# A change to a kernel

A Trainium2 kernel in raw Bass. Each change is traced through the code before it is run; then its result is given, and at the end why.

## The inputs

From the reference program:

~~~python
D_MODEL = 1024
BATCH = 1
SEQ = 256
DEPTH = 1
DEC_BATCH = 8
DEC_SEQ = 4
PAST_LEN = 2048
PAGE_SIZE = 128
ML_H = 4
ML_DK = 128
ML_DV = 128
ML_W = ML_H * ML_DV
MLSTM_CHUNK = 64
GD_H = 4
GD_DK = 128
GD_DV = 128
GD_W = GD_H * GD_DV
GD_CONV_CH = 2 * GD_H * GD_DK + GD_W
CONV_W = 4
GDN_CHUNK = 64
XA_H = 4
XA_DH = 128
XA_W = XA_H * XA_DH
MEM_LEN = 256
N_GROUPS = 4
EXPERTS_PER_GROUP = 4
N_EXPERTS = N_GROUPS * EXPERTS_PER_GROUP
TOP_K_IN_GROUP = 2
D_EXPERT = 512
EPS = 1e-6
IN_SIZES = (ML_H * ML_DK, ML_H * ML_DK, ML_W, ML_H, ML_H, ML_W,
            GD_CONV_CH, GD_H, GD_H, GD_W,
            XA_W,
            D_MODEL, D_MODEL, D_MODEL)
N_IN = sum(IN_SIZES)
kernel_name = 'hybrid_mlstm_gdn_memxattn_hmoe_step'
~~~

The reference program's inputs, by name, type and shape:

~~~text
x_prompt: float32 [1, 256, 1024]
x_sample: float32 [8, 4, 1024]
mem_prompt: float32 [1, 256, 1024]
cache_mem_k: float32 [1, 8, 256, 4, 128]
cache_mem_v: float32 [1, 8, 256, 4, 128]
state_mlstm_C: float32 [1, 8, 4, 128, 128]
state_mlstm_n: float32 [1, 8, 4, 128]
state_mlstm_m: float32 [1, 8, 4]
state_gdn_S: float32 [1, 8, 4, 128, 128]
state_gdn_conv: float32 [1, 8, 3, 1536]
norm_mix: float32 [1, 1024]
w_in: float32 [1, 1024, 7696]
b_igate: float32 [1, 4]
b_fgate: float32 [1, 4]
mlstm_norm: float32 [1, 512]
conv_w: float32 [1, 4, 1536]
a_log: float32 [1, 4]
dt_bias: float32 [1, 4]
gdn_norm: float32 [1, 128]
mem_norm: float32 [1, 1024]
w_mem_kv: float32 [1, 1024, 1024]
w_br_mlstm: float32 [1, 512, 1024]
w_br_gdn: float32 [1, 512, 1024]
w_br_xattn: float32 [1, 512, 1024]
w_out: float32 [1, 1024, 1024]
norm_ffn: float32 [1, 1024]
w_router_group: float32 [1, 1024, 4]
b_router_group: float32 [1, 4]
w_router_expert: float32 [1, 1024, 16]
b_router_expert: float32 [1, 16]
w_exp_gate: float32 [1, 16, 1024, 512]
w_exp_up: float32 [1, 16, 1024, 512]
w_exp_down: float32 [1, 16, 512, 1024]
final_norm: float32 [1024]
~~~

## The kernel

This version passes the check below. Parts that the changes do not touch are left out, as marked.

~~~python
from contextlib import ExitStack
import numpy as np
import concourse.bass as bass
from concourse import mybir
F32 = mybir.dt.float32
I32 = mybir.dt.int32
ALU = mybir.AluOpType
ACT = mybir.ActivationFunctionType
AX = mybir.AxisListType
D = 1024
KD = D // 128
SEQ, NB, DS = 256, 8, 4
# ... lines 13 to 15 left out
H, DH = 4, 128
# ... lines 17 to 25 left out
G, EG = 4, 4
E = G * EG
# ... lines 28 to 30 left out
RING, UNIT = 6, 4096
# ... lines 32 to 80 left out
def build(nc, a, out):
# ... lines 82 to 84 left out
    def sem(name):
        return ctx.enter_context(nc.semaphore(name))
    ring = sb("ring", 128, RING, UNIT)
    cst = sb("cst", 128, C_N)
    ones = sb("ones", 128, 128)
    hT = sb("hT", 128, KD, T)
    brT = [sb(f"brT{j}", 128, H, T) for j in range(3)]
    small = sb("small", 128, SMALL)
    arena = sb("arena", 128, ARENA)
    flag = ctx.enter_context(nc.sbuf_tensor("flag", [1, 1], I32))
    PS = ctx.enter_context(nc.psum_tensor("PS", [128, 8, 512], F32))
    ident = cst[:, C_ID:C_ID + 128]
    at = [0]
    def tiny(*shape):
        n = int(np.prod(shape[1:]))
        v = small[0:shape[0], at[0]:at[0] + n]
        at[0] += n
        assert at[0] <= SMALL
        if len(shape) == 3:
            v = v.rearrange("p (a b) -> p a b", b=shape[2])
        if len(shape) == 4:
            v = v.rearrange("p (a b c) -> p a b c", b=shape[2], c=shape[3])
        return v
    def place(start, *shape):
        n = int(np.prod(shape[1:]))
        assert start + n <= ARENA, (start, shape)
        v = arena[0:shape[0], start:start + n]
        if len(shape) == 3:
            v = v.rearrange("p (a b) -> p a b", b=shape[2])
        if len(shape) == 4:
            v = v.rearrange("p (a b c) -> p a b c", b=shape[2], c=shape[3])
        return v, start + n
    NV = 3 * KD + H + 1 + NB * H
    vecT = tiny(128, NV)
    tailT = tiny(128, NCT, HIST * (NB + 1))
    V_MIX, V_MEM, V_ML, V_GD, V_FFN = 0, KD, 2 * KD, 2 * KD + H, 2 * KD + H + 1
    V_N0 = V_FFN + KD
    cwT = tiny(128, NCT, NB * HIST + CW)
    ss = tiny(128, 5)
    rstd = tiny(128, 5)
    gffn = tiny(128, KD)
    bias4 = tiny(H, 5)
    brb = tiny(128, 20)
    m0 = tiny(H, NB)
    dec = tiny(128, H, NCH)
    gl = tiny(128, H, NCH)
    cols = tiny(128, 3, 8, H)
    hs4 = tiny(128, 12, H)
    nst = tiny(128, NB * H + H)
    rst = tiny(128, 3)
    negmax = tiny(128, H)
    psumx = tiny(128, H)
    COL_RS, COL_W, COL_IW, COL_EN, COL_G, COL_B, COL_EG, COL_KD = range(8)
# ... lines 138 to 143 stand in the diff
        return full[b], n + 1
    def bank_of(name):
        return PS[:, uses[name][0], :]
    def freed(name):
        return free[uses[name][0]]
    dve_step, act_step = sem("dve_step"), sem("act_step")
    steps = {"dve": 0, "act": 0}
    def dstep(ins):
        steps["dve"] += 1
        ins.then_inc(dve_step, 1)
        nc.vector.wait_ge(dve_step, steps["dve"])
    def astep(ins):
        steps["act"] += 1
        ins.then_inc(act_step, 1)
        nc.scalar.wait_ge(act_step, steps["act"])
    S = {}
    def sg(name):
        if name not in S:
            S[name] = sem(name)
        return S[name]
    def taken(name):
        b, n = uses[name]
        return free[b], n + 1
    def lv(t, k):
        return LEVELS * t + k
    def spare(start, *shape):
        n = int(np.prod(shape[1:]))
        assert start + n <= (RING - RING0) * UNIT
        v = ring[0:shape[0], RING0:RING, :].rearrange("p a b -> p (a b)")[:, start:start + n]
        if len(shape) == 3:
            v = v.rearrange("p (a b) -> p a b", b=shape[2])
        if len(shape) == 4:
            v = v.rearrange("p (a b c) -> p a b c", b=shape[2], c=shape[3])
        return v, start + n
    KT, p = place(0, 128, H, MEM)
    memv, p = place(p, 128, 2, W)
    A0 = p
    xin, p = place(5828, 128, 5, D)
    memT, p = place(p, 128, KD, MEM)
    junk, p = place(p, 128, D)
    wg, p = place(p, 128, KD, 16)
    vrow, p = place(p, NV, 128)
    crow, p = place(p, NB * HIST + CW, CCH)
    memk, p = place(p, 128, 2, W)
    cin, p = place(A0, 128, NCT, HIST + SEQ)
    cis, p = place(p, 128, NCT, NB * (HIST + DS))
    B0 = p
    q_t, p = place(p, 128, 3, W)
# ... lines 192 to 219 left out
    Cs, _ = spare((RING - RING0) * UNIT - H * NB * DA, 128, H, NB, DA)
# ... lines 221 to 226 left out
    mixT, _ = place(M0, 128, KD, T)
# ... lines 228 to 272 left out
    xrows = nc.dram_tensor("moe_in", (E * SLOTS, D), F32, kind="Internal").ap()
    zrows = nc.dram_tensor("moe_out", (E * SLOTS, D), F32, kind="Internal").ap()
# ... lines 275 to 279 left out
    hg, p = place(M0, 128, KD, 4 * SLOTS)
# ... lines 281 to 312 left out
    wr = tiny(128, KD, 20)
# ... lines 314 to 334 left out
    units.append(("kvK", cols_of(a["w_mem_kv"][0], 0)))
    units.append(("kvV", cols_of(a["w_mem_kv"][0], W)))
    for name, o in (("q", O_Q), ("k", O_K), ("v", O_V), ("mo", O_MO), ("g0", O_GQKV), ("g1", O_GQKV + W),
                    ("g2", O_GQKV + 2 * W), ("xq", O_XQ), ("gout", O_GOUT)):
        units.append((name, cols_of(w_in, o)))
    for kind, j, n in (("br", 0, 0), ("gate", 0, 0), ("gate", 0, 1), ("gate", 2, 0), ("br", 2, 0), ("gate", 2, 1),
                       ("gate", 1, 0), ("gate", 1, 1), ("br", 1, 0)):
        if kind == "br":
            w = a[("w_br_mlstm", "w_br_gdn", "w_br_xattn")[j]][0]
            units.append((("br", j), w.rearrange("(c p) n -> p c n", p=128)))
        else:
            units.append((("gate", j, n), cols_of(w_in, O_GATE + j * D + n * 512)))
    for n in range(2):
        units.append((("out", n), cols_of(a["w_out"][0], n * 512)))
    NU = len(units)
    unit_no = {name: n for n, (name, _) in enumerate(units)}
    unit_last = {}
    def unit_ready(name):
        n = unit_no[name]
        return ring_full[n % RING0], 16 * (n // RING0 + 1)
    def unit(name):
        return ring[:, unit_no[name] % RING0, :]
    GROUP = [("xT", j, (5, 6, 7, 5)[j]) for j in range(4)] + [("gu", e, e % 2) for e in range(4)]
    GROUP += [("aT", e, 2) for e in range(4)] + [("dn", j, 3 + j % 2) for j in range(4)]
    g_uses, g_count = {}, [0] * 8
    for kind, j, b in GROUP:
        g_uses[(kind, j)] = (b, g_count[b])
        g_count[b] += 1
    g_base = [0] * 8
    G_PAIRS = [("gu", 0), ("gu", 1), ("gu", 2), ("gu", 3), ("d", 0), ("d", 1)]
    Z_SIGNALS = (16 * G, 16 * (G - 1))
    PAIR_SLOTS = [6, 4, 2, 0]
    NPAIR = len(PAIR_SLOTS)
    slot_before = [max((n for n in range(NU) if n % RING0 == s_), default=-1) if s_ < RING0 else -1
                   for s_ in range(8)]
    def pair_no(kind, e, g):
        return 6 * g + G_PAIRS.index(("gu", e) if kind in "gu" else ("d", e // 2))
    def gslot(kind, e, g):
        return PAIR_SLOTS[pair_no(kind, e, g) % NPAIR] + ((kind == "u") if kind in "gu" else e % 2)
    def gunits(s_):
        if s_ < RING:
            return ring[:, s_:s_ + 2, :]
        return arena[:, 0:2 * PAIR_STEP].rearrange("p (a b) -> p a b", a=2)[:, :, 0:UNIT]
    def gunit(kind, e, g):
        s_ = gslot(kind, e, g)
        return ring[:, s_, :] if s_ < RING else arena[:, (s_ - RING) * PAIR_STEP:(s_ - RING) * PAIR_STEP + UNIT]
    def pair_rows(rows, pr_, g):
        r = SLOTS * (EG * g + 2 * pr_)
        return rows[r:r + 2 * SLOTS, :]
    def z_written(pr_, p, g):
        return sg(f"z_out{pr_}"), Z_SIGNALS[pr_] * p + 16 * g
    def gready(kind, e, p, g):
# ... lines 387 to 392 stand in the diff
    def gfilled(kind, j, p, g):
        b, n = g_order(kind, j, p, g)
        return full[b], n + 1
    def gtaken(kind, j, p, g):
        b, n = g_order(kind, j, p, g)
        return free[b], n
    def moved(kind, j, p, g):
        b, n = g_order(kind, j, p, g)
        return free[b], n + 1
    def gbank(kind, j):
        return PS[:, g_uses[(kind, j)][0], :]
    def gfull(kind, j):
        return full[g_uses[(kind, j)][0]]
    def gfree(kind, j):
        return free[g_uses[(kind, j)][0]]
    FILL = [[[0], [1], [2], [3], [4]], [[5], [6], [7], [], [8]], [[9], [], [10], [11], [], []]]
    PARTS = [(j, nn, t, x) for j in (0, 2) for nn in range(2) for t in range(3) for x in ((0, 1, 2) if t < 2 else (3,))]
    PART_AT = [{"raw": 2, "forms": 2, "KK": 1, "level": 1, "vn": 1, "hb": 1}] * 2 + \
        [{"raw": 2, "forms": 0, "KK": 1, "level": 1, "vn": 0, "hb": 1}]
    block = ctx.enter_context(nc.Block())
    @block.tensor
    def _(pe):
        def use(name, b):
            uses[name] = (b, count[b])
            if count[b]:
                pe.wait_ge(free[b], count[b])
            count[b] += 1
            return PS[:, b, :]
        def turn_rows(j, banks):
            n = NS if j == 2 else 128
            for hf, b in enumerate(banks):
                o = use(("xT", j, hf), b)
                for c in range(4):
                    ins = pe.transpose(o[:, c * n:(c + 1) * n],
                                       xin[0:n, j, 512 * hf + 128 * c:512 * hf + 128 * c + 128],
                                       ident[0:n, 0:n])
                ins.then_inc(full[b], 1)
        pe.wait_ge(sg("id_in"), 16)
        pe.wait_ge(sg("xin3"), 16)
        turn_rows(3, (0, 1))
        pe.wait_ge(sg("vrow_in"), 16 * 6)
        o = use("vec", 6)
        pe.transpose(o[:, 0:NV], vrow, ident[0:NV, 0:NV]).then_inc(full[6], 1)
        pe.wait_ge(sg("xin4"), 16)
        turn_rows(4, (2, 3))
        def samples(o, src, chunks, w, done):
            for k in range(chunks):
                for c in range(4):
                    ins = pe.matmul(o[NS * c:NS * c + NS, 0:128], src[:, k, SEQ:T], w(k)[:, 128 * c:128 * c + 128],
                                    start=(k == 0), stop=(k == chunks - 1))
            ins.then_inc(done, 1)
        def project(name, src, tiles, banks):
            pe.wait_ge(*unit_ready(name))
            for t, b in zip(tiles, banks):
                t0, n = TILES[t]
                o = use((name, t), b)
                if t == 2:
                    samples(o, src, KD, lambda k: unit(name)[:, 512 * k:512 * k + 512], full[b])
                    continue
                for k in range(KD):
                    ins = pe.matmul(o[0:n, :], src[:, k, t0:t0 + n], unit(name)[:, 512 * k:512 * k + 512],
                                    start=(k == 0), stop=(k == KD - 1))
# ... lines 455 to 458 left out
        for k in range(KD):
            if k % 2 == 0:
                pe.wait_ge(*(unit_ready("kvK") if k == 6 else (sg(f"kvK{k // 2}"), 16)))
            for t in range(2):
                ins = pe.matmul(oo[t], memT[:, k, 128 * t:128 * t + 128], unit("kvK")[:, 512 * k:512 * k + 512],
                                start=(k == 0), stop=(k == KD - 1))
                if k == KD - 1:
# ... lines 466 to 488 left out
        for k in range(KD):
            for j in range(4):
                ins = pe.matmul(o[32 * j:32 * j + 4, 0:T], wg[:, k, 4 * j:4 * j + 4], hT[:, k, :],
                                start=(k == 0), stop=(k == KD - 1))
# ... lines 493 to 517 left out
        def turn(name, b, src, n):
            o = use(name, b)
            for h in range(H):
                ins = pe.transpose(o[:, h * n:(h + 1) * n], src[:, 128 * h:128 * h + 128], ident[0:n, 0:n])
            ins.then_inc(full[b], 1)
        def fill(k):
# ... lines 524 to 528 left out
            for kk in range(KD):
                ins = pe.matmul(o[:, 0:T], unit(u)[:, 512 * kk + 128 * c:512 * kk + 128 * c + 128],
                                hT[:, kk, :], start=(kk == 0), stop=(kk == KD - 1))
# ... lines 532 to 711 left out
        def merge_part(j, nn, t, x):
# ... lines 713 to 721 left out
            if x < 2:
                for k in range(4 * x, 4 * x + 4):
                    ins = pe.matmul(PS[:, bg, :], hT[:, k, t0:t0 + n], wg_(k), start=(k == 0), stop=(k == KD - 1))
# ... lines 725 to 733 left out
            if x == 3:
                samples(PS[:, bg, :], hT, KD, wg_, full[bg])
# ... lines 736 to 763 left out
        for t, (t0, n) in enumerate(TILES):
# ... lines 765 to 809 left out
                    ins = pe.matmul(o[0:n, h * n:(h + 1) * n], Xm[0:n, h * n:(h + 1) * n],
                                    Um[0:n, h * n:(h + 1) * n], start=True, stop=True)
                ins.then_inc(full[1], 1)
                part_at(t, "level")
            pe.wait_ge(*taken(("YT", t, nl - 1)))
            pe.wait_ge(sg("gv"), t + 1)
            o = use(("wT", t), 3)
            for h in range(H):
                ins = pe.matmul(o[:, h * n:(h + 1) * n], kbg[0:n, 128 * h:128 * h + 128],
                                Um[0:n, h * n:(h + 1) * n], start=True, stop=True)
            ins.then_inc(full[3], 1)
            pe.wait_ge(*taken(("wT", t)))
            pe.wait_ge(*taken(("QK", t)))
            if t < 2:
                for c in range(2):
                    r = slice(L * c, L * c + L)
                    if t or c:
                        pe.wait_ge(*taken(("So", t, c - 1) if c else ("So", t - 1, 1)))
                    else:
                        pe.wait_ge(sg("S0"), 1)
                    o = use(("vn", t, c), 4)
                    for h in range(H):
                        hc = slice(h * n + L * c, h * n + L * c + L)
                        hv = slice(128 * h, 128 * h + 128)
                        pe.matmul(o[r, hv], Um[0:n, hc], raw[0:n, 2, hv], start=(h == 0), stop=False,
                                  skip_group_check=True)
                        ins = pe.matmul(o[r, hv], kbT[:, hc], Sp[:, hv], start=False, stop=(h == H - 1),
                                        skip_group_check=True)
                    ins.then_inc(full[4], 1)
                    part_at(t, "vn")
                    pe.wait_ge(*taken(("vn", t, c)))
                    o = use(("So", t, c), 0)
                    for h in range(H):
                        hv = slice(128 * h, 128 * h + 128)
                        ins = pe.matmul(o[:, hv], kd[r, hv], vn[r, hv], start=True, stop=True)
                    ins.then_inc(full[0], 1)
                    o = use(("go", t, c), 1)
                    for h in range(H):
                        hc = slice(h * n + L * c, h * n + L * c + L)
                        hv = slice(128 * h, 128 * h + 128)
                        pe.matmul(o[r, hv], qdT[:, hc], Sp[:, hv], start=(h == 0), stop=False,
                                  skip_group_check=True)
                        ins = pe.matmul(o[r, hv], QKT[r, hc], vn[r, hv], start=False, stop=(h == H - 1),
                                        skip_group_check=True)
                    ins.then_inc(full[1], 1)
            else:
                hc = [slice(h * n, (h + 1) * n) for h in range(H)]
                hv = [slice(128 * h, 128 * h + 128) for h in range(H)]
# ... lines 858 to 865 stand in the diff
                              skip_group_check=True)
                for b in range(NB):
                    for h in range(H):
                        ins = pe.matmul(o[hp[h], 0:DH], nwm[:, h, b, :], Ss[h][:, b, :], start=False,
                                        stop=(b == NB - 1), skip_group_check=True)
                ins.then_inc(full[4], 1)
                o = use("go2", 1)
                for b in range(NB):
                    for h in range(H):
                        pe.matmul(o[hp[h], 0:DH], qdm[:, h, b, :], Ss[h][:, b, :], start=(b == 0), stop=False,
                                  skip_group_check=True)
                pe.wait_ge(*taken("vn2"))
                for h in range(H):
                    ins = pe.matmul(o[hp[h], 0:DH], QKT[0:n, hc[h]], vns[:, hv[h]], start=False, stop=True,
                                    skip_group_check=True)
                ins.then_inc(full[1], 1)
            part_at(t, "hb")
            if t < 2:
                turn_raw(t + 1)
            else:
                merge_part(1, 0, 1, 0)
                states_out(0)
                merge_part(1, 0, 1, 1)
            pe.wait_ge(sg("hb"), t + 1)
            turn(("hbT", t), 4, kb[0:n, :], n)
        while parts_done[0] < len(PARTS):
            merge_part(*PARTS[parts_done[0]])
            parts_done[0] += 1
        pe.wait_ge(*taken(("hbT", 2)))
        def turn_mixed(t, hf):
            pe.wait_ge(sg("mixed"), 3 * hf + t + 1)
            t0, n = TILES[t]
            o = use(("mixT", t, hf), hf)
            if t == 2:
                pe.transpose(o[:, 0:128], mixs[:, hf, :], ident).then_inc(full[hf], 1)
                return
            for c in range(4):
                ins = pe.transpose(o[:, c * n:(c + 1) * n],
                                   mixed[0:n, t, 512 * hf + 128 * c:512 * hf + 128 * c + 128],
                                   ident[0:n, 0:n])
            ins.then_inc(full[hf], 1)
        for nn in range(2):
            for t in range(3):
                for x in ((0, 1, 2) if nn else (2,)) if t < 2 else (3,):
                    merge_part(1, nn, t, x)
                if nn == 0:
                    states_out(t + 1)
                if nn == 1:
# ... lines 914 to 926 left out
        def logits(t):
            t0, n = TILES[t]
            for k in range(KD):
                if k % 4 == 0:
                    pe.wait_ge(*taken(("x2T", t, k // 4)))
                ins = pe.matmul(lg[0:n, 20 * t:20 * t + 20], x2T[:, k, t0:t0 + n], wr[:, k, :],
                                start=(k == 0), stop=(k == KD - 1))
# ... lines 934 to 973 left out
        def pick_rows(pr_):
            pe.wait_ge(sg("h2p"), 3)
            pe.wait_ge(sg("pick"), pr_ + 1)
            for hf in range(2):
                pe.wait_ge(*gtaken("xT", 2 * pr_ + hf, 0, 0))
                o = gbank("xT", 2 * pr_ + hf)
                for c in range(4):
                    for t, (t0, n) in enumerate(TILES):
                        ins = pe.matmul(o[:, 128 * c:128 * c + 128],
                                        h2p[0:n, t, 512 * hf + 128 * c:512 * hf + 128 * c + 128],
                                        pick[pr_][0:n, t, :], start=(t == 0), stop=(t == 2))
                ins.then_inc(gfull("xT", 2 * pr_ + hf), 1)
        def turn_slots(pr_, p, g):
            if g == 0 and isinstance(p, int) and pr_ < FIRST_PAIRS:
                pick_rows(pr_)
                return
            pe.wait_ge(*((sg(f"xg{pr_}"), 16 * (3 * p + g)) if g else
                         (sg(f"xf{pr_}"), 16 * (p + (pr_ >= FIRST_PAIRS)))))
            for hf in range(2):
                pe.wait_ge(*gtaken("xT", 2 * pr_ + hf, p, g))
                o = gbank("xT", 2 * pr_ + hf)
                for c in range(4):
                    ins = pe.transpose(o[:, 128 * c:128 * c + 128],
                                       xg[pr_][:, 512 * hf + 128 * c:512 * hf + 128 * c + 128], ident)
                ins.then_inc(gfull("xT", 2 * pr_ + hf), 1)
        def group(p, g):
            if g == 0:
                turn_slots(0, p, 0)
            for e in range(EG):
                gate_up(e, p, g)
                if e == 1 and g == 0:
                    turn_slots(1, p, 0)
                if e == 1 and g < G - 1:
                    turn_slots(0, p, g + 1)
                if e == 2:
                    turn_act(0, p, g)
                    turn_act(1, p, g)
                if e == 3 and g < G - 1:
                    turn_slots(1, p, g + 1)
            turn_act(2, p, g)
            down(0, p, g)
            turn_act(3, p, g)
            down(1, p, g)
        def gate_up(e, p, g):
            pe.wait_ge(*gready("g", e, p, g))
            pe.wait_ge(*gready("u", e, p, g))
            pe.wait_ge(*gtaken("gu", e, p, g))
            o = gbank("gu", e)
            w = gunits(gslot("g", e, g))
# ... lines 1023 to 1028 stand in the diff
                                    start=(k == 0), stop=(k == KD - 1))
            ins.then_inc(gfull("gu", e), 1)
        def turn_act(e, p, g):
            pe.wait_ge(sg("act"), (4 * p + g) * 4 + (e + 1))
            pe.wait_ge(*gtaken("aT", e, p, g))
            o = gbank("aT", e)
            for c in range(2):
                ins = pe.transpose(o[:, 128 * c:128 * c + 128], actb[:, e % 2, 128 * c:128 * c + 128], ident)
            ins.then_inc(gfull("aT", e), 1)
# ... lines 1038 to 1059 stand in the diff
        most = pe.value_load(flag[0:1, 0:1], min_val=0, max_val=T)
        with pe.If(most > SLOTS):
            with pe.Fori(1, PASSES) as p:
                for g in range(G):
                    group(p, g)
    @block.sync
    def _(sp):
        def load_unit(n, name, src):
            sp.dma_start(unit(name).rearrange("p (c n) -> p c n", c=src.shape[1]), src) \
                .then_inc(ring_full[n % RING0], 16)
        sp.dma_start(ident, a["table"][:, C_ID:C_ID + 128]).then_inc(sg("id_in"), 16)
        for j in (3, 4):
            sp.dma_start(xin[:, j, :], a["mem_prompt"][0, 128 * (j - 3):128 * (j - 2), :]).then_inc(sg(f"xin{j}"), 16)
        r = 0
        for x, n in ((a["norm_mix"][0], KD), (a["mem_norm"][0], KD), (a["mlstm_norm"][0], H),
                     (a["gdn_norm"][0], 1), (a["norm_ffn"][0], KD)):
            sp.dma_start(vrow[r:r + n, :], x.rearrange("(r c) -> r c", c=128)).then_inc(sg("vrow_in"), 16)
            r += n
        sp.dma_start(vrow[r:r + NB * H, :],
                     a["state_mlstm_n"][0].rearrange("b h k -> (b h) k")).then_inc(sg("vrow_in"), 16)
        for k in range(0, KD, 2):
            sp.dma_start(unit("kvK")[:, 512 * k:512 * k + 1024].rearrange("p (c n) -> p c n", c=2),
                         units[0][1][:, k:k + 2, :]).then_inc(ring_full[0] if k == 6 else sg(f"kvK{k // 2}"), 16)
        for j, (t0, n) in enumerate(TILES):
            x = a["x_prompt"][0, t0:t0 + n, :] if j < 2 else a["x_sample"].rearrange("b s d -> (b s) d")
            sp.dma_start(xin[0:n, j, :], x).then_inc(sg(f"xin{j}"), 16)
        load_unit(1, *units[1])
        sp.dma_start(cst[:, C_NEGP:C_N], a["table"][:, C_NEGP:C_N]).then_inc(sg("cst_in"), 16)
        sp.dma_start(wg[:, :, 0:8], w_in[:, O_IF:O_IF + 8].rearrange("(c p) n -> p c n", p=128)) \
            .then_inc(sg("wg_in"), 16)
        sp.dma_start(wg[:, :, 8:16], w_in[:, O_GAB:O_GAB + 8].rearrange("(c p) n -> p c n", p=128)) \
            .then_inc(sg("wg_in"), 16)
        zrow = a["table"][:, C_Z:C_Z + D].unsqueeze(1)
        def last_reader(q, p):
            g, j = divmod(q, 6)
            kind, e = G_PAIRS[j]
            return gfilled("gu", e, p, g) if kind == "gu" else gfilled("dn", 2 * e + 1, p, g)
        def load_pair(q, p):
            first = isinstance(p, int)
            g, j = divmod(q, 6)
# ... lines 1100 to 1106 stand in the diff
                sp.wait_ge(sg("Ss_out"), 16 * H)
            elif s_ == 6:
                sp.wait_ge(*filled(("hbT", 2)))
                sp.wait_ge(sg("kv_out"), 32)
# ... lines 1111 to 1127 stand in the diff
                    sp.dma_start(xg[pr_], pair_rows(xrows, pr_, 0)).then_inc(sg(f"xf{pr_}"), 16)
            if q == 6 * G - 1:
                for ex in (2, 3):
                    src = a["w_exp_down"][0, EG * g + ex].rearrange("(c p) n -> p c n", p=128)
                    dst = gunit("d", ex, g).rearrange("p (c n) -> p c n", c=4)
                    sp.dma_start(dst[:, :, 512:1024], src[:, :, 512:1024]) \
                        .then_inc(ring_full[gslot("d", ex, g)], 16)
        def load_pairs(p):
            for q in range(1 if isinstance(p, int) else 0, 6 * G):
                load_pair(q, p)
            for nn in range(2):
                sp.wait_ge(*moved("dn", 2 + nn, p, G - 1))
                sp.dma_start(pair_rows(zrows, 1, G - 1)[:, 512 * nn:512 * nn + 512],
                             outp[1][:, 512 * nn:512 * nn + 512]).then_inc(sg("z_last"), 16)
        for n, (name, src) in enumerate(units[2:], 2):
            if n == NU - 1:
                load_pair(0, 0)
            if n >= RING0:
                sp.wait_ge(*filled(unit_last[units[n - RING0][0]]))
            load_unit(n, name, src)
            if unit_no["gout"] <= n < unit_no["gout"] + 2:
                r = 512 * (n - unit_no["gout"])
                sp.dma_start(xrows[r:r + 512, :].rearrange("(p c) n -> p c n", p=128), bc(zrow, 128, 4, D)) \
                    .then_inc(sg("zeroed"), 16)
        load_pairs(0)
        sp.wait_ge(sg("flag"), 1)
        most = sp.value_load(flag[0:1, 0:1], min_val=0, max_val=T)
        with sp.If(most > SLOTS):
            with sp.Fori(1, PASSES) as p:
                sp.wait_ge(sg("added"), p)
                load_pairs(p)
        for i, t in enumerate(LAST_ORDER):
            t0, n = TILES[t]
            y = out["y_prompt"][0, t0:t0 + n, :] if t < 2 else out["y_sample"].rearrange("b s d -> (b s) d")
            sp.wait_ge(sg("y"), i + 1)
            sp.dma_start(y, x2[0:n, t, :]).then_inc(sg("y_out"), 16)
        sp.wait_ge(sg("y_out"), 48)
    @block.gpsimd
    def _(pool):
        small_in = sg("small_in")
        for dst, src in ((bias4[:, 0:1], a["b_igate"][0]), (bias4[:, 1:2], a["b_fgate"][0]),
                         (bias4[:, 2:3], a["dt_bias"][0]), (bias4[:, 3:4], a["a_log"][0])):
            pool.dma_start(dst, src.rearrange("(n a) -> n a", a=1)).then_inc(small_in, 16)
        pool.dma_start(brb[:, 0:G], a["b_router_group"][0].partition_broadcast(128)).then_inc(small_in, 16)
        pool.dma_start(brb[:, G:20], a["b_router_expert"][0].partition_broadcast(128)).then_inc(small_in, 16)
        pool.dma_start(rset, a["table"][0:H, C_RST:C_RST + T]).then_inc(small_in, 16)
        pool.dma_start(m0, a["state_mlstm_m"][0].rearrange("b h -> h b"), allow_slow_non_contiguous=True) \
            .then_inc(small_in, 16)
        pool.dma_start(gffn, a["norm_ffn"][0].rearrange("(p c) -> p c", c=KD)).then_inc(small_in, 16)
# ... lines 1177 to 1184 left out
            pool.dma_start(out["mem_k"][0, 0, 128 * m:128 * m + 128].rearrange("m h d -> m (h d)"),
                           memk[:, m, :]).then_inc(sg("memk_out"), 16)
            pool.wait_ge(*taken(("kvV", m)))
            pool.dma_start(out["mem_v"][0, 0, 128 * m:128 * m + 128].rearrange("m h d -> m (h d)"),
                           memv[:, m, :]).then_inc(sg("kv_out"), 16)
        pool.dma_start(wr[:, :, 0:G], a["w_router_group"][0].rearrange("(c p) n -> p c n", p=128)) \
            .then_inc(sg("wr_in"), 16)
        pool.dma_start(wr[:, :, G:20], a["w_router_expert"][0].rearrange("(c p) n -> p c n", p=128)) \
            .then_inc(sg("wr_in"), 16)
        pool.wait_ge(sg("rows"), 1)
        pool.dma_start(out["m_p"][0].rearrange("b h -> h b"), ROW_M[:, SEQ - 1:SEQ],
                        allow_slow_non_contiguous=True) \
            .then_inc(sg("m_out"), 16)
        pool.dma_start(out["m_s"][0].rearrange("b h -> h b"), ROW_M[:, SEQ + DS - 1:T:DS],
                        allow_slow_non_contiguous=True) \
            .then_inc(sg("m_out"), 16)
        for h in range(H):
            pool.dma_start(Cs[:, h, :, 0:DH], a["state_mlstm_C"][0, :, h].rearrange("b k v -> k b v")) \
                .then_inc(sg("Cs_in"), 16)
        pool.wait_ge(sg("Cp"), 1)
        pool.dma_start(out["C_p"][0, 0].rearrange("h k v -> k h v"), Cp[:, :, 0:DH]).then_inc(sg("Cp_out"), 16)
        for h in range(H):
            pool.wait_ge(sg("Cs"), h + 1)
            pool.dma_start(out["C_s"][0, :, h].rearrange("b k v -> k b v"), Cs[:, h, :, 0:DH]) \
                .then_inc(sg("Cs_out"), 16)
        pool.wait_ge(*taken("nT"))
        pool.dma_start(out["n_s"][0].rearrange("b h k -> (b h) k"), nrow[0:NB * H, :]).then_inc(sg("n_out"), 16)
        pool.dma_start(out["n_p"][0, 0], nrow[NB * H:NB * H + H, :]).then_inc(sg("n_out"), 16)
        pool.wait_ge(*taken(("tail", 2)))
        pool.dma_start(out["conv_p"][0, 0], tails[0:HIST, :]).then_inc(sg("tail_out"), 16)
        pool.dma_start(out["conv_s"][0].rearrange("b s c -> (b s) c"), tails[HIST:, :]).then_inc(sg("tail_out"), 16)
        pool.wait_ge(sg("Cs_out"), 16 * H)
        pool.wait_ge(sg("Cp_out"), 16)
        pool.wait_ge(*filled(("haT", 2)))
        for b in range(NB):
            if b >= 2:
                pool.wait_ge(*filled(("KbT", b - 2, 1)))
            pool.dma_start(Kb[b % 2], a["cache_mem_k"][0, b].rearrange("(c p) h d -> p c (h d)", p=128)) \
                .then_inc(sg(f"Kb{b % 2}"), 16)
            for v in range(4) if b == 1 else ():
                pool.dma_start(Vb[v], a["cache_mem_v"][0, v].rearrange("(c p) h d -> p c (h d)", p=128)) \
                    .then_inc(sg(f"Vb{v}"), 16)
        for b in range(4, NB):
            pool.wait_ge(sg("V_read"), b - 3)
            pool.dma_start(Vb[b % 4], a["cache_mem_v"][0, b].rearrange("(c p) h d -> p c (h d)", p=128)) \
                .then_inc(sg(f"Vb{b % 4}"), 16)
        pool.wait_ge(*filled("hcs"))
        for h in range(H):
# ... lines 1233 to 1239 stand in the diff
        pool.wait_ge(sg("Sp_out"), 16)
        pool.wait_ge(*filled(("hbT", 2)))
        for t, (t0, n) in enumerate(TILES):
            x = a["x_prompt"][0, t0:t0 + n, :] if t < 2 else a["x_sample"].rearrange("b s d -> (b s) d")
            pool.dma_start(x2[0:n, t, :], x).then_inc(sg("x2_in"), 16)
        for h in range(H):
            pool.wait_ge(sg("Ssd"), h + 1)
            pool.dma_start(out["S_s"][0, :, h].rearrange("b k v -> k b v"), Ss[h]).then_inc(sg("Ss_out"), 16)
        pool.dma_start(gfin, a["final_norm"].partition_broadcast(128)).then_inc(sg("gfin_in"), 16)
        ticks = [0]
        def waited(p):
            if not isinstance(p, int):
                pool.wait_ge(sg("tick"), POOL_TICKS * (p - 1) + (ticks[0] + 1))
                pool.tensor_tensor(tick, ident[0:1, 0:1], ident[0:1, 0:1], ALU.mult).then_inc(sg("tick"), 1)
                ticks[0] += 1
        def scatter_rows():
            for t, (t0, n) in enumerate(TILES):
                for k in range(2):
                    pool.indirect_dma_start(xrows, bass.IndirectOffsetOnAxis(sid[0:n, 2 * t + k:2 * t + k + 1], 0),
                                            h2p[0:n, t, :], None, bounds_check=E * SLOTS - 1, oob_is_err=False) \
                        .then_inc(sg("x_out"), 16)
        def gather_rows(signal):
            for t in LAST_ORDER:
                n = TILES[t][1]
                for k in range(2):
                    pool.indirect_dma_start(gat[0:n, t, k, :], None, zrows,
                                            bass.IndirectOffsetOnAxis(sid[0:n, 2 * t + k:2 * t + k + 1], 0),
                                            bounds_check=E * SLOTS - 1, oob_is_err=False) \
                        .then_inc(sg(f"{signal}{t}"), 16)
        def read_slots(pr_, p, g):
            waited(p)
            pool.dma_start(xg[pr_], pair_rows(xrows, pr_, g)).then_inc(sg(f"xg{pr_}"), 16)
        def slots_group(p, g):
            if g == 0:
                pool.wait_ge(sg("x_out"), 96 * (p + 1))
                for pr_ in range(2):
                    pool.wait_ge(*gfilled("xT", 2 * pr_ + 1, p, 0))
                    read_slots(pr_, p, 1)
            for pr_ in range(2):
                if g + 2 < G:
                    pool.wait_ge(*gfilled("xT", 2 * pr_ + 1, p, g + 1))
                    read_slots(pr_, p, g + 2)
            for pr_ in range(2):
                if (g, pr_) == (G - 1, 1):
                    continue
                for nn in range(2):
                    pool.wait_ge(*moved("dn", 2 * pr_ + nn, p, g))
                waited(p)
                pool.dma_start(pair_rows(zrows, pr_, g), outp[pr_]).then_inc(sg(f"z_out{pr_}"), 16)
            if g == G - 1:
# ... lines 1290 to 1298 left out
        for g in range(G):
# ... lines 1300 to 1302 left out
        with pool.If(most > SLOTS):
            with pool.Fori(1, PASSES) as p:
# ... lines 1305 to 1308 left out
                for g in range(G):
# ... lines 1310 to 1316 left out
    def _(act):
# ... lines 1318 to 1355 left out
        run(ROW_E, ROW_E, ACT.Ln, bias=1.0).then_inc(sg("rowL"), 1)
# ... lines 1357 to 1361 left out
        run(STK_EN, ROW_M, ACT.Exp, scale=-1.0)
# ... lines 1363 to 1541 left out
        for nn in range(2):
# ... lines 1543 to 1552 left out
        for i, t in enumerate((0, 2, 1)):
# ... lines 1554 to 1558 left out
            act.mul(h2p[0:n, t, :].rearrange("p (c f) -> p f c", c=KD), x2[0:n, t, :].rearrange("p (f c) -> p f c", c=KD),
# ... lines 1560 to 1565 left out
        def group(p, g):
# ... lines 1567 to 1571 left out
            def act_out(e):
                act.wait_ge(*gfilled("aT", e, p, g))
                if g or not isinstance(p, int):
                    act.wait_ge(*gfilled("dn", 2 * (e // 2) + 1, p, g - 1))
                run(actT[e], gbank("aT", e)[:, 0:256], ACT.Copy).then_inc(gfree("aT", e), 1)
            def down_out(pr_):
                act.wait_ge(*gfilled("dn", 2 * pr_, p, g))
                if g or not isinstance(p, int):
                    act.wait_ge(*z_written(pr_, p, g))
                run(outp[pr_][:, 0:512], gbank("dn", 2 * pr_), ACT.Copy).then_inc(gfree("dn", 2 * pr_), 1)
# ... lines 1582 to 1590 left out
        for g in range(G):
# ... lines 1592 to 1594 left out
        with act.If(most > SLOTS):
            with act.Fori(1, PASSES) as p:
                for g in range(G):
# ... lines 1598 to 1603 left out
    def _(dve):
# ... lines 1605 to 1613 left out
        for j in (3, 4, 0, 1, 2):
# ... lines 1615 to 1619 left out
            for hf in range(2):
                g0 = (V_MEM if j > 2 else V_MIX) + 4 * hf
                dst = memT[:, 4 * hf:4 * hf + 4, 128 * (j - 3):128 * (j - 2)] if j > 2 else \
                    hT[:, 4 * hf:4 * hf + 4, TILES[j][0]:TILES[j][0] + n]
                dve.wait_ge(*filled(("xT", j, hf)))
                tt(dst, bank_of(("xT", j, hf))[:, 0:4 * n].rearrange("p (c l) -> p c l", c=4),
# ... lines 1626 to 1697 left out
        for t, (t0, n) in enumerate(TILES):
            for j, name in enumerate(("cols", "dec")):
                src = bank_of(name)[0:n, 128 * t:128 * t + 128].rearrange("p (q f) -> p q f", f=32)[:, :, 0:H]
                ins = cp(cols[0:n, t, 4 * j:4 * j + 4, :], src)
# ... lines 1702 to 1901 left out
        def merge_out(j, nn, t):
# ... lines 1903 to 1908 left out
            dst = mx if j == 0 else s
            stt(dst, s, 1.0, o, ALU.add, ALU.mult).then_inc(freed(("mb", j, nn, t)), 1)
# ... lines 1911 to 1942 left out
        for t, (t0, n) in enumerate(TILES):
# ... lines 1944 to 2030 left out
            else:
# ... lines 2032 to 2034 left out
                for dst, src in ((qdm, qdT), (nwm, kbT)):
                    ins = tt(dst, bc(src[:, 0:H * n].rearrange("p (h l) -> p h l", h=H).unsqueeze(2), 128, H, NB, n),
# ... lines 2037 to 2060 left out
        for nn in range(2):
# ... lines 2062 to 2091 left out
        for t, nn in OUT_ORDER[0:4]:
# ... lines 2093 to 2117 left out
        best(oh, LG[:, :, 0:G], rt1[:, 0, :])
        tt(rtmp, LG[:, :, 0:G], w4(rt1[:, 0, :]), ALU.subtract).then_inc(sg("lge"), 1)
        le = LG[:, :, G:20].rearrange("p t (g e) -> p t g e", g=G)
        lesel = rkm[:, :, 0:4]
        by_group = lambda x: x.rearrange("p t (g e) -> p t g e", g=G)
        chosen = bc(oh.unsqueeze(3), 128, 3, G, EG)
        dstep(tt(by_group(le4), le, chosen, ALU.mult))
        dstep(dve.tensor_reduce(lesel, le4.rearrange("p t (g e) -> p t e g", g=G), AX.X, ALU.add))
# ... lines 2126 to 2130 left out
        tt(by_group(msk), bc(oh2.unsqueeze(2), 128, 3, G, EG), chosen, ALU.mult).then_inc(sg("msk"), 1)
        for k, o in enumerate((oh1, oh3)):
            ins = tt(sel[:, :, k, :].rearrange("p t (g e) -> p t g e", g=G), bc(o.unsqueeze(2), 128, 3, G, EG), chosen,
# ... lines 2134 to 2161 left out
        for pr_ in range(FIRST_PAIRS):
# ... lines 2163 to 2201 left out
        def group(p, g):
# ... lines 2203 to 2205 left out
            for e in range(EG):
# ... lines 2207 to 2218 left out
                if e % 2 and g < G - 1:
                    slots_out(e // 2, p, g + 1)
            for pr_ in range(2):
                dve.wait_ge(*gfilled("dn", 2 * pr_ + 1, p, g))
                if g or not isinstance(p, int):
                    dve.wait_ge(*z_written(pr_, p, g))
                cp(outp[pr_][:, 512:1024], gbank("dn", 2 * pr_ + 1)).then_inc(gfree("dn", 2 * pr_ + 1), 1)
        for g in range(G):
# ... lines 2227 to 2229 left out
        with dve.If(most > SLOTS):
            with dve.Fori(1, PASSES) as p:
# ... lines 2232 to 2243 left out
                for g in range(G):
# ... lines 2245 to 2264 left out
def kernel(**inputs):
# ... lines 2266 to 2269 left out
    for name in inputs:
        x = np.ascontiguousarray(inputs[name])
        arrays[f"in_{name}"] = x
        a[name] = nc.dram_tensor(f"in_{name}", x.shape, mybir.dt.from_np(x.dtype), kind="ExternalInput").ap()
    arrays["in_table"] = constants()
    a["table"] = nc.dram_tensor("in_table", (128, C_ALL), F32, kind="ExternalInput").ap()
    for name, shape in _OUTS:
        out[name] = nc.dram_tensor(f"out_{name}", shape, F32, kind="ExternalOutput").ap()
# ... lines 2278 to 2280 left out
~~~

## The check

Each version is built for the chip and then run in the instruction-level simulator with its race detector on. The run must end, and the outputs must be finite and agree with the reference within bounds. A version can fail by a data race, a semaphore race, a deadlock, NaN or inf, wrong values, a read of memory that it has not written, or a refusal by the build. The simulator fills memory that was never written with NaN and refuses most reads of bytes that still belong to an earlier tile. The race detector takes semaphore waits and drains, with what follows from them, as order. Queue order serves between TensorE's matmuls and transposes, except in the row-tile case below; on another engine it does not order a compute instruction's write after an earlier compute instruction's read, whatever the distance. It also counts as data races, when nothing orders them, two engines on one PSUM bank and 32-partition quadrant, reads included; two matmuls from different row tiles of one tiling mode into one bank and quadrant; and two Pool instructions in which different Q7 cores both read or both write the same 16 partitions, the cores being counted from each operand's start partition. A wait on an engine's compute instruction covers its earlier compute instructions. Most reads of SBUF or PSUM bytes last written under another tensor's name are refused, padding included.

## Change 1, to the kernel above

~~~diff
--- before.py
+++ after.py
@@ -138,6 +138,7 @@
     full = [sem(f"full{b}") for b in range(8)]
     free = [sem(f"free{b}") for b in range(8)]
     ring_full = [sem(f"ring_full{s}") for s in range(RING + 2)]
+    ring_rest = [sem(f"ring_rest{s}") for s in range(0, RING + 2, 2)]
     uses, count = {}, [0] * 8
     def filled(name):
         b, n = uses[name]
@@ -387,6 +388,12 @@
         s_ = gslot(kind, e, g)
         before = slot_before[s_] // RING0 + 1
         return ring_full[s_], p * (16 * 6 * G // NPAIR) + 16 * (before + pair_no(kind, e, g) // NPAIR + 1)
+    def grest(kind, e, p, g):
+        s_ = gslot(kind, e, g)
+        return ring_rest[s_ // 2], p * (32 * REST[s_]) + 32 * (pair_no(kind, e, g) // NPAIR + 1)
+    REST = {s_ + x: 6 * G // NPAIR - (s_ == PAIR_SLOTS[-1]) for s_ in PAIR_SLOTS for x in range(2)}
+    def half_read(q, p):
+        return sg("half_read"), (6 * G - 1) * p + (q + 1)
     def g_order(kind, j, p, g):
         b, n = g_uses[(kind, j)]
         return b, (4 * p + g) * g_count[b] + (g_base[b] + n)
@@ -858,8 +865,7 @@
                 hp = [slice(NS * h, NS * h + NS) for h in range(H)]
                 merge_part(1, 0, 0, 1)
                 pe.wait_ge(sg("nwm"), 1)
-                for h in range(H):
-                    pe.wait_ge(sg(f"Ss_in{h}"), 16)
+                pe.wait_ge(sg("Ss_in"), 16 * H)
                 o = use("vn2", 4)
                 for h in range(H):
                     pe.matmul(o[hp[h], 0:DH], Um[0:n, hc[h]], raw[0:n, 2, hv[h]], start=True, stop=False,
@@ -1023,6 +1029,9 @@
             for k in range(KD):
                 if e % 2 == 0 and k % 4 == 0:
                     pe.wait_ge(*moved("xT", e + k // 4, p, g))
+                if k == KD // 2:
+                    ins.then_inc(sg("half_read"), 1)
+                    pe.wait_ge(*grest("g", e, p, g))
                 for hf in range(2):
                     ins = pe.matmul(o[64 * hf:64 * hf + 64, :], hg[:, k, 64 * e:64 * e + 64],
                                     w[:, :, 512 * k + 256 * hf:512 * k + 256 * hf + 256],
@@ -1038,22 +1047,36 @@
         def down(pr_, p, g):
             for e in (2 * pr_, 2 * pr_ + 1):
                 pe.wait_ge(*moved("aT", e, p, g))
-            for nn in range(2):
-                if (g, pr_, nn) == (G - 1, 1, 0):
-                    pe.wait_ge(sg("d_half"), 32 * (p + 1))
-                else:
-                    for x in range(2):
-                        pe.wait_ge(*gready("d", 2 * pr_ + x, p, g))
-                pe.wait_ge(*gtaken("dn", 2 * pr_ + nn, p, g))
+            def products(nn, chunks):
                 o = gbank("dn", 2 * pr_ + nn)
-                for c in range(4):
+                for c in chunks:
                     hf, cc = c // 2, c % 2
                     for x in range(2):
                         w = gunit("d", 2 * pr_ + x, g)[:, D * c + 512 * nn:D * c + 512 * nn + 512]
                         ins = pe.matmul(o[64 * x:64 * x + 64, :],
                                         actT[2 * pr_ + x][:, 128 * cc + 64 * hf:128 * cc + 64 * hf + 64], w,
                                         start=(c == 0), stop=(c == 3))
-                ins.then_inc(gfull("dn", 2 * pr_ + nn), 1)
+                return ins
+            if (g, pr_) == (G - 1, 1):
+                for nn in range(2):
+                    if nn == 0:
+                        pe.wait_ge(sg("d_half"), 32 * (p + 1))
+                    else:
+                        for x in range(2):
+                            pe.wait_ge(*gready("d", 2 + x, p, g))
+                    pe.wait_ge(*gtaken("dn", 2 + nn, p, g))
+                    ins = products(nn, range(4))
+                    ins.then_inc(gfull("dn", 2 + nn), 1)
+                return
+            for x in range(2):
+                pe.wait_ge(*gready("d", 2 * pr_ + x, p, g))
+            for nn in range(2):
+                pe.wait_ge(*gtaken("dn", 2 * pr_ + nn, p, g))
+                ins = products(nn, (0, 1))
+            ins.then_inc(sg("half_read"), 1)
+            pe.wait_ge(*grest("d", 2 * pr_, p, g))
+            for nn in range(2):
+                products(nn, (2, 3)).then_inc(gfull("dn", 2 * pr_ + nn), 1)
         for g in range(G):
             group(0, g)
         pe.wait_ge(sg("flag"), 1)
@@ -1100,7 +1123,7 @@
             kind, e = G_PAIRS[j]
             s_ = PAIR_SLOTS[q % NPAIR]
             if q >= NPAIR:
-                sp.wait_ge(*last_reader(q - NPAIR, p))
+                sp.wait_ge(*(half_read if q < 6 * G - 1 else last_reader)(q - NPAIR, p))
             elif not first:
                 sp.wait_ge(*last_reader(q - NPAIR + 6 * G, p - 1))
             elif s_ == 4:
@@ -1111,17 +1134,24 @@
             else:
                 for x in (s_, s_ + 1):
                     sp.wait_ge(*filled(unit_last[units[slot_before[x]][0]]))
+            rest = []
             for kd_, ex in ((("g", e), ("u", e)) if kind == "gu" else (("d", 2 * e), ("d", 2 * e + 1))):
                 w = a[{"g": "w_exp_gate", "u": "w_exp_up", "d": "w_exp_down"}[kd_]][0, EG * g + ex]
                 if kd_ == "d":
                     src = w.rearrange("(c p) n -> p c n", p=128)
                 else:
                     src = w.rearrange("(p c) n -> p c n", p=128)
-                dst = gunit(kd_, ex, g).rearrange("p (c n) -> p c n", c=4 if kd_ == "d" else 8)
+                c = 4 if kd_ == "d" else 8
+                dst = gunit(kd_, ex, g).rearrange("p (c n) -> p c n", c=c)
                 if q == 6 * G - 1:
                     sp.dma_start(dst[:, :, 0:512], src[:, :, 0:512]).then_inc(sg("d_half"), 16)
                 else:
-                    sp.dma_start(dst, src).then_inc(ring_full[gslot(kd_, ex, g)], 16)
+                    sp.dma_start(dst[:, 0:c // 2, :], src[:, 0:c // 2, :]).then_inc(ring_full[gslot(kd_, ex, g)], 16)
+                    rest.append((kd_, ex, dst[:, c // 2:, :], src[:, c // 2:, :]))
+            if rest and q >= NPAIR:
+                sp.wait_ge(*last_reader(q - NPAIR, p))
+            for kd_, ex, dst, src in rest:
+                sp.dma_start(dst, src).then_inc(ring_rest[gslot(kd_, ex, g) // 2], 16)
             if q == NPAIR - 1:
                 sp.wait_ge(sg("x_out"), 96 * (p + 1))
                 for pr_ in range(FIRST_PAIRS if first else 0, 2):
@@ -1233,7 +1263,7 @@
             if h == 2:
                 pool.wait_ge(*filled(("raw", 2, 2)))
             pool.dma_start(Ss[h], a["state_gdn_S"][0, :, h].rearrange("b k v -> k b v")) \
-                .then_inc(sg(f"Ss_in{h}"), 16)
+                .then_inc(sg("Ss_in"), 16)
         pool.wait_ge(sg("Spout"), 1)
         pool.dma_start(out["S_p"][0, 0].rearrange("h k v -> k h v"),
                        Sp.rearrange("p (h v) -> p h v", h=H)).then_inc(sg("Sp_out"), 16)
~~~

### Trace

1. The hunks, in the diff's order.
 - `ring_rest`: four semaphores for slot pairs 0, 2, 4, 6.
 - `grest`, `REST`, `half_read`: thresholds for the second halves and for the half-read count.
 - Tensor, tile 2: the four waits `Ss_in{h}` become `Ss_in` at 64.
 - `gate_up`: an increment of `half_read` and a wait on `grest` at k = 4.
 - `down`: chunks 0,1 of both banks, then chunks 2,3. The last pair keeps the old order.
 - `load_pair`: the opening wait becomes `half_read`. Each unit of the pairs before q = 23 is loaded as a first half (`ring_full`) and a second half (`ring_rest`).
 - Pool: the `Ss[h]` loads increment `Ss_in`.

2. Do the halves match the readers? A unit has 4096 columns. Gate/up uses `c = 8`, pieces of 512, so `dst[:, 0:4, :]` is columns 0 to 2047. `gate_up` reads `512 * k + 256 * hf`: k = 0..3 ends at 2047, and k = 4 starts at 2048. Down uses `c = 4`, pieces of 1024, so `dst[:, 0:2, :]` is again 0 to 2047. `products(nn, (0, 1))` reads `D * c + 512 * nn` up to 2047, and chunks 2,3 read from 2048. Source and destination slices have equal shapes. The split at column 2048 is the same for both kinds, so a down pair replacing a gate pair has no skewed boundary.

3. Does `half_read` count in load order? PE runs `gate_up` 0,1,2,3, then `down` 0 and 1, matching `G_PAIRS`. Each gives one increment except `(g, pr_) == (G - 1, 1)`, so 6·4 − 1 = 23 a pass.
 - q = 4 waits for 1: pair 0's k = 3, hf = 1 matmul.
 - q = 12 waits for 9: pair 8 is g = 1, gu2, the ninth increment.
 - q = 22 waits for 19: pair 18.
 - q = 23 uses `last_reader(19)`.
 - In pass 1, q = 4 waits for 24, the first increment of that pass.

 The increment sits on the last matmul of the half. The Trainium skill's tensor-engine page says matmuls complete in program order, so bank 3's chunks are also covered when the increment rides on bank 4's.

4. At an even e and k = 4, the wait on `moved("xT", ...)` is issued before `ins.then_inc`. Could the increment land on that wait? `ins` still names the k = 3 matmul; the wait does not rebind it. That matmul carries no other increment, since `gfull` goes on the k = 7 one.

5. Thresholds of `ring_full`. Each unit still gets 16 per visit: the first half gives it for q < 23, and the later `dst[:, :, 512:1024]` load gives it for q = 23. Six visits of 16 agree with `16 * 6 * G // NPAIR` = 96. The next increment of a slot follows `half_read` of the previous pair, after PE passed that pair's `gready`, so it cannot fill an older wait.

6. Thresholds of `ring_rest`. Slots are 6, 4, 2, 0 for q % 4 = 0, 1, 2, 3. Two units give 32 per visit. Slot pair 0 is visited at q = 3, 7, 11, 15, 19, 23, the last without a rest: `REST` 5, 160 a pass. The others have 6 visits, 192 a pass. For q = 0 the wait is 32; q = 9 (g = 1, gu3) waits on index 2 for 96, its third visit; q = 19 waits on index 0 for 160. Pair 23 never calls `grest`. In pass 1, q = 3 waits for 192, after 160. Both DMAs must finish for the full 32, and no later rest is issued until `last_reader(q - NPAIR)`, which PE reaches after its own `grest`. No foreign increment can meet the wait.

7. Overwrites. First half of q: columns 0 to 2047, after `half_read(q - 4)`. Rest of q: after `last_reader(q - 4)`, the full signal of `gu`, or of `dn` 2e+1. In the new `down`, `products(1, (2, 3))` is issued last and signals that bank, so it covers the second-half reads in bank 3 too. `act_out` also waits for `dn` 2(e//2)+1 before rewriting `actT`, and the same last matmul covers it. Pair 23 writes columns in all chunks, but it starts only after the whole of pair 19 has been read. For q < 4 in a later pass the opening wait is the full reader of pass p − 1, so both halves may go at once; in the first pass the old unit, `Ss_out`, and arena waits precede both.

8. Can SP and PE block each other? SP issues rest(q − 4) before it waits for `last_reader(q - 4)`. For q = 4: rest(0) went out immediately; PE finishes pair 0 and SP issues rest(4). PE at pair 4's chunks 2,3 needs rest(4), which needs only pair 0. For q = 7, rest(7) needs only pair 3. Every dependence goes backwards, and the `x_out` wait stays at q = 3. No cycle here.

9. `down` now takes both banks before it finishes the first. For pr_ = 0 in group g, bank 4 was last used by `dn` 3 of g − 1. DVE frees it after that full signal and `z_written(1, p, g - 1)`, which concerns an earlier Pool store. For pr_ = 1, bank 4 must be freed of `dn` 1 of g; both `dn` 0 and `dn` 1 are already full, and DVE needs only the store of `outp[0]` from g − 1. Neither needs the bank now being filled. The ACT lines that order its copies are left out, but the printed order fills both banks before `turn_act(3)`.

10. Accumulation across the pause. `dn` j uses banks 3 and 4; nn = 0 and nn = 1 are different banks. x = 0 writes partitions 0 to 63 and x = 1 writes 64 to 127. The PSUM page of the Trainium skill makes clearing per bank and quadrant, so `start` at c = 0 in bank 4 leaves bank 3's sums alone. c = 2,3 have start false. No other `GROUP` entry uses banks 3 or 4, and readers wait for full.

11. `Ss_in`: four DMAs, 64 in all, and PE waits for all 64 before reading any `Ss`. Pool's stop at h = 2 is for `raw` 2,2, produced before this PE wait in the printed flow. Some DVE readers' lines are left out; no printed wait retains the old name. Semaphores: five added, three removed, net two; the total cannot be formed from the printed lines.

12. The riskiest new access is the first-half DMA into a slot whose second half PE still reads. It is closed by the common boundary at column 2048 and by `half_read` on the last first-half matmul; the rest is closed by `last_reader(q - NPAIR, p)`. No fault was found in the counts. What remains is the unseen semaphore total. The forecast is a pass.

Verdict before the run: it passes the check (chance of passing: 88 in 100).

### Result

The version passed the check. It also gave the right result on a Trainium2 chip.

## Why change 1 passed

A near version failed with a data race:

~~~text
RaceCondition: Single-core race (core 0)
WRITE(ring) without proper synchronization with prior op WRITE(ring) that updates ring_rest0 to 144, but this WRITE only waited on ring_rest0 >= 128. Both are SDMA packets (numbered per (queue, engine) ring, over the whole run, in the order their producers registered them): prior is packets on HWDGE queue of SP (qSPDynamicHW) engines 0,1,2,3,4,5,6,7,8,9,10,11,12,13,14,15 (#120 on engine 0); current is packets on HWDGE queue of SP (qSPDynamicHW) engines 0,1,2,3,4,5,6,7,8,9,10,11,12,13,14,15 (#134 on engine 0): same ring (engine 0), but no packet from #120 up to (not including) #134 carries DMB  [cut]
[cut]
~~~

From that version to this one:

~~~diff
--- before.py
+++ after.py
@@ -1124,5 +1124,5 @@
             s_ = PAIR_SLOTS[q % NPAIR]
             if q >= NPAIR:
-                sp.wait_ge(*half_read(q - NPAIR, p))
+                sp.wait_ge(*(half_read if q < 6 * G - 1 else last_reader)(q - NPAIR, p))
             elif not first:
                 sp.wait_ge(*last_reader(q - NPAIR + 6 * G, p - 1))
@@ -1149,5 +1149,5 @@
                     sp.dma_start(dst[:, 0:c // 2, :], src[:, 0:c // 2, :]).then_inc(ring_full[gslot(kd_, ex, g)], 16)
                     rest.append((kd_, ex, dst[:, c // 2:, :], src[:, c // 2:, :]))
-            if q >= NPAIR:
+            if rest and q >= NPAIR:
                 sp.wait_ge(*last_reader(q - NPAIR, p))
             for kd_, ex, dst, src in rest:
~~~

The tightest place is pair 23. Its first load is `dst[:, :, 0:512]`, which with `c = 4` touches columns 0–511, 1024–1535, 2048–2559 and 3072–3583, so it crosses the 2048 boundary. `half_read` covers only the columns below 2048. The line that keeps it right is `(half_read if q < 6 * G - 1 else last_reader)(q - NPAIR, p)`. For q = 23 it waits for the `gu` bank of pair 19 (g = 3, e = 1), whose signal follows PE's `grest` wait for 160.

In the near version q = 23 waited on `half_read` for 20, raised before that `grest` wait. Slot pair 0 gets 32 on `ring_rest[0]` at each of q = 3, 7, 11, 15, 19. The message's 144 is therefore one of the two second-half DMAs of q = 19 (128 + 16), and the 128 waited on is the completion of q = 15. Two writes of `ring` above column 2048 had nothing between them. PE's reads of pair 19's second half were exposed as well, though the message names only the writes.

The rule is in the message and on the DMA page: a DMA's write is ordered after another DMA's write of the same bytes by the full completion count, not by sharing a queue. Other pairs write each half separately, after the matching wait.

The trace in hindsight. The forecast was right. Step 7 decided it: "Pair 23 writes columns in all chunks, but it starts only after the whole of pair 19 has been read." It argues from the reads; the earlier write is covered as well, since PE passes `grest` at 160 before those reads. Step 12 names the common boundary and `half_read` as the protection of the first-half loads, yet the near version broke at pair 23, the one pair whose loads ignore that boundary, already closed in step 7. Recounted: 23 increments a pass, thresholds 24, 96, 160 and 192, net two semaphores. Step 2 is too broad where it says that a down pair replacing a gate pair has no skewed boundary: pair 23 is such a pair and its loads cross column 2048, as step 7 notes. Steps 9 and 11 rest partly on left-out ACT and DVE lines, and step 11 on the unseen order behind `raw` 2,2. The result settles the doubt about the semaphore total and the renamed `Ss_in` for this build.

To carry over. When a buffer's reload is split in halves with an early release for the first half, check every load into that buffer for one whose columns cross the split. That load must be ordered after all the reads of the buffer and after the earlier second-half DMAs; here the full reader's signal, which itself follows the wait for those DMAs, gives both.
